# A change to a kernel

A Trainium2 kernel in raw Bass for eight cores. Each change is traced through the code before it is run; then its result is given, and at the end why.

## The inputs

From the reference program:

~~~python
D_MODEL = 1024
BATCH = 8
SEQ = 2048
DEPTH = 2
DEC_BATCH = 128
DEC_SEQ = 1
PAST_LEN = 16384
PAGE_SIZE = 128
N_MIXERS = 2
N_CONV_LAYERS = (DEPTH + 1) // 2
N_GMLP_LAYERS = DEPTH // 2
CONV_WIDTH = 31
CONV_CTX = CONV_WIDTH - 1
GMLP_CHUNK = 128
GMLP_WIDTH = 2 * D_MODEL
GMLP_GROUPS = 8
GMLP_GROUP_DIM = GMLP_WIDTH // GMLP_GROUPS
D_FF = -(-8 * D_MODEL // (3 * 256)) * 256
EPS = 1e-6
kernel_name = "hybrid_conformer_conv_chunk_gmlp_adaln_step"
def setup_inputs(seed: int = 0) -> dict:
    key = jax.random.key(seed)
    ks = iter(jax.random.split(key, 40))
    f32 = jnp.float32
    nrm = lambda shape, s: jax.random.normal(next(ks), shape, f32) * s
    gain = lambda shape: 1.0 + nrm(shape, 0.02)
    D, E, F, C, G = D_MODEL, GMLP_WIDTH, D_FF, GMLP_CHUNK, GMLP_GROUPS
    NA, NB = N_CONV_LAYERS, N_GMLP_LAYERS
    return {
        "x_prompt": nrm((BATCH, SEQ, D), 1.0),
        "x_sample": nrm((DEC_BATCH, DEC_SEQ, D), 1.0),
        "c_prompt": nrm((BATCH, D), 1.0),
        "c_sample": nrm((DEC_BATCH, D), 1.0),
        "state_conv": nrm((NA, DEC_BATCH, CONV_CTX, D), 0.5),
        "w_ada": nrm((DEPTH, D, 6 * D), 0.5 * D ** -0.5),
        "b_ada": nrm((DEPTH, 6 * D), 0.02),
        "norm_mix_g": gain((DEPTH, D)),
        "norm_ffn_g": gain((DEPTH, D)),
        "final_norm_g": gain((D,)),
        "conv_w_pw1": nrm((NA, D, 2 * D), D ** -0.5),
        "conv_b_pw1": nrm((NA, 2 * D), 0.02),
        "conv_w_dw": nrm((NA, CONV_WIDTH, D), CONV_WIDTH ** -0.5),
        "conv_b_dw": nrm((NA, D), 0.02),
        "conv_ln_g": gain((NA, D)),
        "conv_ln_b": nrm((NA, D), 0.02),
        "conv_w_pw2": nrm((NA, D, D), D ** -0.5),
        "conv_b_pw2": nrm((NA, D), 0.02),
        "gmlp_w_in": nrm((NB, D, 2 * E), D ** -0.5),
        "gmlp_b_in": nrm((NB, 2 * E), 0.02),
        "gmlp_ln_g": gain((NB, E)),
        "gmlp_ln_b": nrm((NB, E), 0.02),
        "gmlp_w_s": nrm((NB, G, C, C), C ** -0.5),
        "gmlp_b_s": gain((NB, G, C)),
        "gmlp_w_out": nrm((NB, E, D), E ** -0.5),
        "gmlp_b_out": nrm((NB, D), 0.02),
        "ffn_w_gate": nrm((DEPTH, D, F), D ** -0.5),
        "ffn_w_up": nrm((DEPTH, D, F), D ** -0.5),
        "ffn_w_down": nrm((DEPTH, F, D), F ** -0.5),
    }
~~~

## The kernel

This version passes the check below. Parts that the changes do not touch are left out, as marked.

~~~python
import contextlib
import numpy as np
import concourse.bass as bass
import concourse.mybir as mybir
from concourse.bass_utils import run_bass_kernel_spmd
F32 = mybir.dt.float32
BF16 = mybir.dt.bfloat16
I32 = mybir.dt.int32
AF = mybir.ActivationFunctionType
ALU = mybir.AluOpType
AX = mybir.AxisListType
NCORES = 8
D = 1024
KC = 8
SEQ = 2048
NT = 512
NTI = 4
NS = 16
E = 2048
EC = 16
FF = 2816
FCH = 22
CW = 31
CTX = 30
EPS = 1e-6
SLOT = 4096
NSLOT = 6
UNIT_CHUNKS = (4, 4, 4, 2, 4, 4)
NU = len(UNIT_CHUNKS)
PP_LAYOUT = [('nmg0', 8), ('nmg1', 8), ('nfg0', 8), ('nfg1', 8), ('fng', 8), ('bada0', 48), ('bada1', 48),
# ... lines 31 to 33 left out
PP_OFF = {}
# ... lines 35 to 38 left out
NPP = _o
NX = NS
SUBS = ((0, 0, 248, NX), (0, 248, 264, 0), (1, 0, NT, 0), (2, 0, NT, 0), (3, 0, NT, 0))
NSUB = len(SUBS)
LASTSUB = (1, 2, 3, 4)
def width(sub):
    return SUBS[sub][2] + SUBS[sub][3]
class Count:
    def __init__(self, known):
        self.sem = None
        self.n = 0
        self.known = known
        self.seen = {}
    def did(self, *key):
        self.n += 1
        self.seen[key] = self.n
        return self.sem, 1
    def landed(self, *key):
        self.n += 16
        self.seen[key] = self.n
        return self.sem, 16
    def mark(self, *key):
        self.seen[key] = self.n
    def at(self, *key):
        assert not self.known or key in self.known, key
        return self.sem, self.known.get(key, 1)
    def all(self):
        return self.sem, max(self.known.values(), default=1)
class Lane:
    def __init__(self, engine):
        self.engine = engine
        self.past = {}
    def wait_ge(self, sem, value):
        if self.past.get(sem.name, 0) < value:
            self.past[sem.name] = value
            self.engine.wait_ge(sem, value)
NORMS = {}
# ... lines 76 to 79 left out
    NORMS['g', _t] = dict(l=1, half=1, dst=33.5 if _t % 2 == 0 else 0, rs=71.5, tm=(73.5,), chunks=True)
    NORMS['h', _t] = dict(l=1, half=2, dst=(8, 33.5, 16.25, 24.25)[_t], rs=71.5, tm=(73.5,), chunks=False)
def weight_plan():
    def unit(l, u):
        return [('g', l, u), ('u', l, u), ('d', l, u)]
    p = [('ada', 0, j, h) for j in (1, 0) for h in (0, 1)] + [('pw1', h) for h in range(4)]
    p += [('ada', 0, j, h) for j in (2, 3, 4, 5) for h in (0, 1)]
    p += [('pw2', 0), ('pw2', 1)]
    a1 = [('ada', 1, j, h) for j in range(6) for h in (0, 1)]
    p += unit(0, 0) + a1[0:2] + unit(0, 1)
    for u in range(1, 5):
        p += a1[2 * u:2 * u + 2] + unit(0, u + 1)
    p += [('wv', h) for h in range(4)] + [('wu', 0, h) for h in range(4)]
    for t in range(NTI):
        if t:
            p += [('wu', t, h) for h in range(4)]
        if t == 0:
            p += a1[10:12]
        wo = [('wo', t, h) for h in range(4)]
        p += wo + unit(1, 0) if t == 2 else wo
    for u in range(1, NU):
        p += unit(1, u)
    return p
class Background:
    def __init__(self):
        self.q = []
    def add(self, tag, gen):
        self.q.append((tag, gen))
    def step(self, n=1):
        for _ in range(n):
            while self.q:
                if next(self.q[0][1], self) is self:
                    self.q.pop(0)
                    continue
                break
    def finish(self, tag):
        while any(t == tag for t, _ in self.q):
            for _ in self.q[0][1]:
                pass
            self.q.pop(0)
def stages():
    out = []
    emit = out.append
    bank_n = [0, 0]
    kept = set()
    bg = Background()
    def bank():
        while True:
            b = bank_n[0] % 8
            bank_n[0] += 1
            if b not in kept:
                return b
# ... lines 132 to 134 left out
    def pump(n=99):
        while plan and slots and n:
            n -= 1
            k, old = slots.pop(0)
            key = plan.pop(0)
            where[key] = k
            emit(('load', key, k, old))
    def free(key):
        emit(('free', key))
        slots.append((where[key], key))
        pump()
    def steps(g, n):
        for _ in range(n):
            next(g, None)
    def norm(nid):
        lag = len(NORMS[nid]['tm'])
        for a in (0, 4):
            emit(('nsq', nid, a))
            yield
        yield
        if nid in (('g', 1), ('h', 1), ('h', 2), ('h', 3)):
            yield
            yield
        emit(('nsum', nid, bank()))
        yield
        emit(('nrs', nid))
        yield
        for c in range(KC):
            if c >= lag:
                emit(('nfin', nid, c - lag))
            emit(('nst', nid, c))
            yield
        for c in range(KC - lag, KC):
            emit(('nfin', nid, c))
# ... lines 169 to 181 left out
    def sample_norm(nid):
        emit(('snsq', nid))
        yield
        yield
        emit(('sn', nid, bank()))
        yield
    def ada(l, j, h, b=None):
        emit(('ada', l, j, h, bank() if b is None else b))
        free(('ada', l, j, h))
        emit(('adat', l, j, h))
    def ffn_tile(l, u, sub, hid, place, tick):
        n = UNIT_CHUNKS[u]
        for hc in range(n):
            emit(('gu', l, u, sub, hc, bank(), bank(), hid, place))
            tick()
            if (l, u, sub, hc) == (1, NU - 1, NSUB - 1, 1):
                bg.step(1)
        if u == NU - 1 and sub == NSUB - 1:
            free(('g', l, u))
            free(('u', l, u))
            if l == 1:
                bg.finish(('fin', NTI - 2))
                emit(('lstart',))
                for h, m0 in ((0, 0), (0, 4), (1, 0)):
                    emit(('ldn', h, m0, [bank() for _ in range(4)], hid))
                emit(('lsum', 0, bank()))
                emit(('lrs', 0))
                emit(('ldn', 1, 4, [bank() for _ in range(4)], hid))
                emit(('lout', 0))
                emit(('lsum', 1, bank()))
                emit(('lrs', 1))
                emit(('lout', 1))
                return
        for m0 in (0, 4):
            banks = [bank() for _ in range(4)]
            emit(('dn', l, u, sub, m0, banks, hid))
            for mi in range(4):
                emit(('dnx', l, u, sub, m0 + mi, banks[mi], hid))
                if mi % 2 == 1:
                    tick()
    def ffn_phase(l, before=None, halves=(), last=None, done=()):
        it = 0
        for u in range(NU):
            if before is not None:
                before(u)
            lastu = u == NU - 1
            for sub in range(NSUB):
                t = SUBS[sub][0]
                if u == 0 and sub not in done:
                    bg.finish(('f' if l == 0 else 'h', t))
                if lastu and sub > 1 and last is not None:
                    last(t - 1)
                if u > 0 or sub not in done:
                    ffn_tile(l, u, sub, it % 2, 1, lambda: bg.step(1 if sub < 2 else 2))
                it += 1
                if t in (1, 2) and 2 * u + t - 1 < len(halves):
                    ada(*halves[2 * u + t - 1])
            for k in ('d',) if lastu else ('g', 'u', 'd'):
                free((k, l, u))
        if last is not None and l == 0:
            last(NTI - 1)
    def z_tile(t):
        for j in range(KC):
            emit(('z', t, j, bank(), bank()))
            yield
    un = [0]
    def taps(p):
        emit(('u', p, un[0] % 4))
        un[0] += 1
# ... lines 251 to 265 left out
    def ln_half(h):
        emit(('ln', h))
        kept.clear()
        yield
        def silu(c):
            emit(('silu', h, c))
            if c == 3:
                emit(('back', h, 0))
        for c in range(KC):
            emit(('lnc', h, c))
            if c > 0:
                silu(c - 1)
            yield
        silu(KC - 1)
        yield
    def finish_half(h):
        emit(('back', h, 1))
        emit(('again', h))
    def e_tile(t):
        for m in range(KC):
            emit(('e', t, m, bank()))
            yield
# ... lines 288 to 320 left out
    for _ in n0:
        pass
    halves = [(0, j, h) for j in (2, 3, 4, 5) for h in (0, 1)]
# ... lines 324 to 333 left out
    c0 = dw_half(0)
# ... lines 335 to 354 left out
    for _ in c0:
# ... lines 356 to 358 left out
    c1 = dw_half(1)
# ... lines 360 to 366 left out
    for _ in ln0:
        pass
    finish_half(0)
    steps(c1, 4)
    for h in range(4):
        free(('pw1', h))
    steps(c1, 4)
    emit(('csp',))
    e0, e1 = e_tile(0), e_tile(1)
    for k in range(4):
# ... lines 377 to 382 left out
                pass
    f0, f1 = norm(('f', 0)), norm(('f', 1))
    for k in range(4):
        steps(e1, (3, 3, 2, 0)[k])
        if k == 3:
            steps(f1, 1)
        steps(c1, 1)
        steps(f0, 4)
    for _ in c1:
        pass
    for _ in f0:
        pass
    steps(f1, 1)
    ln1 = ln_half(1)
    steps(ln1, 1)
    steps(f1, 3)
    ticks = [0]
    def tick():
        steps(f1, 1)
        if ticks[0] in (3, 5, 7, 8, 9, 11, 12, 13, 14):
            steps(ln1, 1)
        ticks[0] += 1
    ffn_tile(0, 0, 0, 0, 0, tick)
    ffn_tile(0, 0, 1, 1, 0, tick)
    for _ in ln1:
        pass
    finish_half(1)
    emit(('cssc',))
    ffn_tile(0, 0, 2, 0, 0, lambda: None)
    f2, f3 = norm(('f', 2)), norm(('f', 3))
    e2 = e_tile(2)
    steps(e2, 5)
    steps(f2, 1)
    for _ in e2:
        pass
    steps(f2, 1)
    e3 = e_tile(3)
    for n in (0, 3, 3, 3, 3, 0, 0, 0):
        steps(e3, 1)
        steps(f2, n)
# ... lines 423 to 427 left out
    def before(u):
        if 1 <= u <= 3:
            emit(('gset', u - 1, bank(), bank()) if u == 3 else ('gset', u - 1))
    def last0(t):
        if t in (0, 1):
            bg.add(('g', t), norm(('g', t)))
    ffn_phase(0, before, [(1, j, h) for j in range(5) for h in (0, 1)], last0, (0, 1, 2))
    bg.finish(('g', 0))
    def bank4():
        g = bank_n[1] % 2
        bank_n[1] += 1
        return 4 * g
    def v_tile(t):
        for q in range(4):
            emit(('v', t, q, bank4()))
            if t == 1 and q in (1, 2):
                ada(1, 5, q - 1, (bank_n[1] % 2) * 4 + 3)
# ... lines 445 to 476 left out
    def o_tile(t):
        ob = [bank(), bank()]
        if t == NTI - 1:
            for m in range(2):
                emit(('oa', t, m, ob[m]))
        for m in range(KC):
            emit(('o', t, m, ob[m] if m < 2 else bank()))
            if t == 0 and m % 2 == 1:
                emit(('so', m // 2, bank()))
            if m % 2 == 1:
                free(('wo', t, m // 2))
            bg.step(2 if t < NTI - 1 else 1)
    for _ in sample_norm('g'):
# ... lines 490 to 512 left out
    def last1(t):
        if t == 1:
            emit(('sfsq',))
            emit(('sfin', bank()))
        bg.add(('fin', t), final(t))
    ffn_phase(1, last=last1)
    return out
def build_program():
    first = lay_program(None)[1]
    return lay_program(first)[0]
def lay_program(known):
    nc = bass.Bass("TRN2", target_bir_lowering=False)
    def din(name, shape):
        return nc.dram_tensor(name, list(shape), F32, kind="ExternalInput").ap()
    def dout(name, shape):
        return nc.dram_tensor(name, list(shape), F32, kind="ExternalOutput").ap()
    def scratch(name, shape):
        return nc.dram_tensor(name, list(shape), BF16, kind="Internal").ap()
# ... lines 531 to 557 left out
    SCR = {(n, h): scratch("scr_%s%d" % (n, h), [128, 4096]) for n in ('wu', 'wo') for h in range(4)}
    def sb(name, shape, dt=F32):
        return nc.alloc_sbuf_tensor(name, list(shape), dt)
    X = sb("X", [128, KC, SEQ])
    XS = sb("XS", [128, KC, NS])[:, :, :]
    PP = sb("PP", [128, NPP])
    ONES = sb("ONESB", [128, 128], BF16)[:, :]
    CS = sb("CS", [128, KC, 1 + NS], BF16)[:, :, :]
    MOD = sb("MOD0", [128, 6, KC, 1 + NS])
    DER = sb("DER0", [128, 3, KC, 1 + NS])
    ZS = sb("ZS", [128, KC, NS])[:, :, :]
    VF = sb("VFs", [128, EC, NS])[:, :, :]
    ST2 = sb("ST2", [128, 3 * NS])
    HB1 = sb("HB1", [128, 8])
    ZL = sb("ZL", [128, KC, 32])
    WORK = (nc.sbuf_base + 31) // 32 * 32
    WEND = nc.sbuf_usable_end // 32 * 32
    TEMP = WEND - WORK - NSLOT * SLOT * 2
    PS = nc.alloc_psum_tensor("PS", [128, 8, 512], F32)
    made = {}
    def at(name, kb, shape, dt=F32):
        lo = int(kb * 1024)
        size = int(np.prod(shape[1:])) * (4 if dt == F32 else 2)
        assert lo % 32 == 0 and lo + size <= TEMP, (name, kb)
        if (name, lo) not in made:
            v = nc.alloc_sbuf_tensor_at("%s_%d" % (name, len(made)), list(shape), dt, offset=WORK + lo)
            made[name, lo] = v[tuple(slice(None) for _ in shape)]
        return made[name, lo]
    WNAME = {'ada': 'Wada', 'pw1': 'Wpw1', 'pw2': 'Wpw2', 'g': 'Wg', 'u': 'Wu', 'd': 'Wd', 'wv': 'Wv', 'wu': 'Wgu',
# ... lines 587 to 600 left out
    ORDER = stages()
    W = {}
    SLOT_OF = {}
    for st in ORDER:
# ... lines 605 to 610 left out
    def ppc(name, c):
        o, w = PP_OFF[name]
        return PP[:, o + c:o + c + 1]
    def ppv(name):
        o, w = PP_OFF[name]
        return PP[:, o:o + w]
    def xc(t, c):
        return X[:, c, t * NT:(t + 1) * NT]
    def x3(t, a=0, b=KC):
        return X[:, a:b, t * NT:(t + 1) * NT]
    def modcol(j, c):
        return MOD[:, j, c, 0:1]
    def mods(j):
        return MOD[:, j, :, 1:1 + NS]
    def dercol(j, c):
        return DER[:, j, c, 0:1]
    def ders(j):
        return DER[:, j, :, 1:1 + NS]
    o_w = PP_OFF['wdw'][0]
    WDW = PP[:, o_w:o_w + 248].rearrange("p (c k) -> p c k", c=KC)
    CIN = at("CIN", 62.5, [128, KC, 1 + NS])
    SG = at("SG", 16, [128, NT])
    ZT = at("ZT", 20, [128, 4, KC, 136], BF16)
    ZR = [at("ZR", kb, [128, 2, 4, KC, 136], BF16) for kb in (28.5, 45.5)]
    U = [at("U", 62.5 + 2.25 * i, [128, 9, 32, 4], BF16) for i in range(4)]
    YB = [at("YB", 71.5 + 2 * i, [128, NT], BF16) for i in range(2)]
    YQ = [at("YQ", 72.5 + 2 * i, [128, NT], BF16) for i in range(2)]
    WK = at("WK", 75.5, [128, 32, 9, 4], BF16)
    DE = at("DE", 77.75, [128, 32, 4], BF16)
    OQ = at("OQ", 78, [128, 128], BF16)
    CTXF = at("CTXF", 45.5, [128, KC, NS, CTX])
    SA = at("SA", 18, [128, 2 * KC, NS])
    YS = at("YS", 19, [128, KC, NS])
    HBS = at("HBS", 19.5, [128, KC, NS], BF16)
    BBS = at("BBS", 19.75, [128, KC, NS], BF16)
    BBR = [at("BBR", kb, [128, 4, KC, 256], BF16) for kb in (28.5, 45.5)]
    BBC = [[at("BBC", kb + 8 * k, [128, 4, 4, 256], BF16) for k in range(2)] for kb in (0, 28.5)]
    LN = [[at("LN", kb, [128, 256]) for kb in kbs] for kbs in ((78.25, 79.25, 80.25), (82.5, 83.5, 78.5))]
    TT = [at("TT", 78.5 + 2 * i, [128, NT]) for i in range(2)]
    TTS = at("TTS", 82.5, [128, KC, NS])
    HID = [[at("HID", kb, [128, 4, NT], BF16) for kb in kbs] for kbs in ((62.5, 66.5), (41.5, 45.5))]
    SGT = [[at("SGT", kb, [128, NT]) for kb in kbs] for kbs in ((70.5, 72.5), (49.5, 51.5))]
    SGS = [at("SGS", kb, [128, KC, NS]) for kb in (61.5, 32.5)]
    R = at("R", 57.5, [128, EC, 128])
    ROW = R[0:2, :, :].rearrange("p c t -> p (c t)")
    WT = at("WT", 65.5, [128, 8, 128], BF16)
    BVHL = at("BVHL", 67.5, [128, E], BF16)
    TRILB = at("TRILB", 75.5, [128, 128], BF16)
    VS = [at("V", kb, [128, E]) for kb in (8, 49.5)]
    VNB = at("VNB", 16.25, [128, 4, E], BF16)
    UMS = at("UMS", 32.5, [128, EC, NS], BF16)
    VBS = at("VBS", 84.25, [128, EC, NS], BF16)
    STT = [at("ST", 33.25 + 0.125 * i, [128, 32]) for i in range(2)]
    UM = at("UM", 41.5, [128, EC, NT], BF16)
    UF = [at("Uf", 75.5 + 2 * i, [128, NT]) for i in range(2)]
    MX = [at("MX", 79.5 + 2 * i, [128, NT]) for i in range(2)]
    FRS = at("fRS", 53.5, [128, NT])
    FSQ = at("fSQ", 57.5, [128, KC, NT], BF16)
    FRH = at("fRH", 53.5, [128, 2, NT // 2])
    FSH = at("fSH", 57.5, [128, 2, KC, NT // 2], BF16)
    def norm_out(nid):
        if nid in (('f', 0), ('h', 0)):
            return hf0(nid[0])[:, :, NX:NX + NT]
        return at("H" + nid[0], NORMS[nid]['dst'], [128, KC, NT], BF16)
    def hf0(half):
        return at("H" + half, NORMS[half, 0]['dst'], [128, KC, NX + NT], BF16)
    def norm_rs(nid):
        return at("RS" + nid[0], NORMS[nid]['rs'], [128, NT])
    def norm_tm(nid, c):
        tm = NORMS[nid]['tm']
        return at("TM" + nid[0], tm[c % len(tm)], [128, NT])
    SNORM = {'c': (HBS, ST2[:, 0:NS], SA[:, 0:KC, :], 0, 0),
# ... lines 683 to 687 left out
    HS = SNORM['g'][0]
    def vbuf(t, q):
        return VS[q % 2 if t == 0 else 0]
    def hf(l, sub):
        t, c0, n, ns = SUBS[sub]
        half = 'f' if l == 0 else 'h'
        if t:
            return norm_out((half, t))
        return hf0(half)[:, :, NX + c0 - ns:NX + c0 + n]
# ... lines 697 to 705 left out
    C = {n: Count((known or {}).get(n, {})) for n in names}
    PE, ACT, DVE, POOL = C['pe_done'], C['act_done'], C['dve_done'], C['pool_done']
    SLOTS = [C['slot%d' % k] for k in range(NSLOT)]
    def weights(key):
        return SLOTS[SLOT_OF[key]].at(key)
    def x_there(nid, c):
        l, t = nid
        if l == 'c':
            return C['x%d' % (c // 4)].at() if t == 0 else C['x%d' % (t + 1)].at()
        if l == 'f':
            return DVE.at('e', t, c)
        if l == 'g':
            return DVE.at('dnx', 0, NU - 1, LASTSUB[t], c)
        return DVE.at('o', t, c)
    def tensor(pe):
        empty = {}
        def fill(b, who):
            for w in empty.get(b, ()):
                pe.wait_ge(*w)
            empty[b] = who
        def group(out, pairs, start=True, stop=True):
            n = len(pairs)
            for i, (a, m) in enumerate(pairs):
                ins = pe.engine.matmul(out, lhsT=a, rhs=m, start=(start and i == 0), stop=(stop and i == n - 1))
            return ins
        for st in ORDER:
# ... lines 732 to 744 left out
            elif k == 'nsum':
                _, nid, b = st
                H = norm_out(nid)
# ... lines 748 to 756 left out
            elif k == 'z':
                _, t, j, bg, bv = st
                H = norm_out(('c', t))
# ... lines 760 to 829 left out
                    ins = group(PS[:, b, m * NS:(m + 1) * NS], [(w[:, kc, o:o + 128], BBS[:, kc, :]) for kc in range(KC)])
                ins.then_inc(*PE.did('se'))
            elif k == 'gu':
                _, l, u, sub, hc, b1, b2, hid, place = st
                H, n = hf(l, sub), width(sub)
                wg, wu = W['g', l, u], W['u', l, u]
                cols = slice(hc * 128, (hc + 1) * 128)
                half = 'f' if l == 0 else 'h'
                pe.wait_ge(*weights(('g', l, u)))
                fill(b1, [ACT.at('sg', l, u, sub, hc)])
                pe.wait_ge(*ACT.at('nfin', (half, SUBS[sub][0]), KC - 1))
                if SUBS[sub][3]:
                    pe.wait_ge(*DVE.at('sn', half))
                group(PS[:, b1, 0:n], [(wg[:, kc, cols], H[:, kc, :]) for kc in range(KC)]).then_inc(*PE.did('g', l, u, sub, hc))
                pe.wait_ge(*weights(('u', l, u)))
                fill(b2, [DVE.at('hid', l, u, sub, hc)])
                group(PS[:, b2, 0:n], [(wu[:, kc, cols], H[:, kc, :]) for kc in range(KC)]).then_inc(*PE.did('u', l, u, sub, hc))
            elif k == 'dn':
                _, l, u, sub, m0, banks, hid = st
                n, w = UNIT_CHUNKS[u], width(sub)
                wd, hd = W['d', l, u], HID[0 if (l, u) == (0, 0) and sub < 3 else 1][hid]
                pe.wait_ge(*weights(('d', l, u)))
                for mi in range(4):
                    m = m0 + mi
                    fill(banks[mi], [DVE.at('dnx', l, u, sub, m)])
                    pe.wait_ge(*DVE.at('hid', l, u, sub, n - 2))
                    group(PS[:, banks[mi], 0:w], [(wd[:, hc, m * 128:(m + 1) * 128], hd[:, hc, 0:w]) for hc in range(n - 1)],
                          stop=False)
            elif k == 'dnx':
                _, l, u, sub, m, b, hid = st
                n, w = UNIT_CHUNKS[u], width(sub)
                wd, hd = W['d', l, u], HID[0 if (l, u) == (0, 0) and sub < 3 else 1][hid]
                pe.wait_ge(*DVE.at('hid', l, u, sub, n - 1))
                group(PS[:, b, 0:w], [(wd[:, n - 1, m * 128:(m + 1) * 128], hd[:, n - 1, 0:w])],
                      start=False).then_inc(*PE.did('dnx', l, u, sub, m))
            elif k == 'gset' and st[1] == 2:
                for hb in range(2):
# ... lines 867 to 872 left out
            elif k == 'v':
                _, t, q, b0 = st
                H = norm_out(('g', t))
# ... lines 876 to 904 left out
            elif k == 'ug':
                _, t, c, b = st
                H = norm_out(('g', t))
# ... lines 908 to 980 left out
    def scalar(act):
        a = act.engine
        def root(rs, ps, key, scale):
            a.activation(out=rs, in_=ps, func=AF.Ln, bias=EPS, scale=scale).then_inc(*ACT.did(*key))
            act.wait_ge(*ACT.at(*key))
            return a.activation(out=rs, in_=rs, func=AF.Exp, scale=-0.5)
        for st in ORDER:
# ... lines 988 to 991 left out
            elif k == 'nsq':
# ... lines 993 to 1008 left out
                H = norm_out(nid)
                a.activation(out=H[:, c:c + 4, :], in_=x3(nid[1], c, c + 4), func=AF.Square).then_inc(*ACT.did('nsq', nid, c))
            elif k == 'nrs':
                nid = st[1]
                act.wait_ge(*PE.at('nsum', nid))
                if nid[1] > 0 and nid[0] != 'f':
                    act.wait_ge(*DVE.at('nst', (nid[0], nid[1] - 1), KC - 1))
                elif nid[0] == 'g':
                    act.wait_ge(*DVE.at('hid', 0, 0, 2, 3))
                elif nid[0] == 'h':
                    act.wait_ge(*DVE.at('sn', 'h'))
                elif nid == ('f', 1):
# ... lines 1021 to 1122 left out
                act.wait_ge(*PE.at('sln'))
                a.activation(out=BBS, in_=YS, func=AF.Silu).then_inc(*ACT.did('sln', 'silu'))
            elif k == 'gu':
                _, l, u, sub, hc, b1, b2, hid, place = st
                n = width(sub)
                act.wait_ge(*PE.at('g', l, u, sub, hc))
                if hc > 1:
                    act.wait_ge(*DVE.at('hid', l, u, sub, hc - 2))
                elif (l, u, sub) == (0, 0, 0):
                    act.wait_ge(*PE.at('st', 1, 15))
                elif (l, u, sub) == (0, 0, 3):
                    act.wait_ge(*C['bin2'].at())
                    act.wait_ge(*C['bin3'].at())
                elif (l, u, sub) == (1, 0, 0):
                    act.wait_ge(*PE.at('o', 3, KC - 1))
                else:
                    pu, ps = (u, sub - 1) if sub else (u - 1, NSUB - 1)
                    act.wait_ge(*DVE.at('hid', l, pu, ps, UNIT_CHUNKS[pu] - 2 + hc))
                a.activation(out=SGT[place][hc % 2][:, 0:n], in_=PS[:, b1, 0:n], func=AF.Silu).then_inc(*ACT.did('sg', l, u, sub, hc))
            elif k == 'v':
                _, t, q, b0 = st
# ... lines 1144 to 1215 left out
    def vector(dve):
        v = dve.engine
        def tt(out, in0, in1, op):
            return v.tensor_tensor(out=out, in0=in0, in1=in1, op=op)
        def ts(out, in0, s1, op0, s2=None, op1=None):
            if s2 is None:
                return v.tensor_scalar(out=out, in0=in0, scalar1=s1, scalar2=None, op0=op0)
            return v.tensor_scalar(out=out, in0=in0, scalar1=s1, scalar2=s2, op0=op0, op1=op1)
        def stt(out, in0, s, in1, op0, op1):
            return v.scalar_tensor_tensor(out=out, in0=in0, scalar=s, in1=in1, op0=op0, op1=op1)
        def step(ins, *key):
            ins.then_inc(*DVE.did(*key))
            dve.wait_ge(*DVE.at(*key))
        def wide(ap, n):
            return ap.unsqueeze(2).broadcast_to([128, n, NS])
        def deep(ap, n):
            return ap.unsqueeze(1).broadcast_to([128, n, NS])
        for st in ORDER:
# ... lines 1234 to 1392 left out
                step(tt(TTS, TTS, ders(1), ALU.add), 'se', 1)
                tt(XS, XS, TTS, ALU.add).then_inc(*DVE.did('se'))
            elif k == 'gu':
                _, l, u, sub, hc, b1, b2, hid, place = st
                n = width(sub)
                dve.wait_ge(*ACT.at('sg', l, u, sub, hc))
                dve.wait_ge(*PE.at('u', l, u, sub, hc))
                if hc == 0:
                    if hid_user[l, u, sub] is not None:
                        dve.wait_ge(*PE.at(*hid_user[l, u, sub]))
                    elif (l, u, sub) == (0, 0, 3):
                        dve.wait_ge(*C['bin2'].at())
                        dve.wait_ge(*C['bin3'].at())
                tt(HID[place][hid][:, hc, 0:n], SGT[place][hc % 2][:, 0:n], PS[:, b2, 0:n], ALU.mult).then_inc(*DVE.did('hid', l, u, sub, hc))
            elif k == 'dnx':
                _, l, u, sub, m, b, hid = st
                t, c0, n, ns = SUBS[sub]
                dve.wait_ge(*PE.at('dnx', l, u, sub, m))
                dve.wait_ge(*DVE.at('mod', l, 5, 1))
                dve.wait_ge(*(DVE.at('dnx', l, u - 1, sub, m) if u else DVE.at('e' if l == 0 else 'o', t, m)))
                if u == 0:
                    dve.wait_ge(*ACT.at('nsq', ('f' if l == 0 else 'h', t), 4))
                x, gs = xc(t, m)[:, c0:c0 + n], SGS[0 if (l, u) == (0, 0) else 1]
                ins = stt(x, PS[:, b, ns:ns + n], modcol(5, m), x, ALU.mult, ALU.add)
                if ns:
                    ins.then_inc(*DVE.did('dnp', l, u, sub, m))
# ... lines 1419 to 1424 left out
                if ns and m == KC - 1:
                    dve.wait_ge(*DVE.at('dnx', l, u, sub, m))
                    if u == 0:
                        dve.wait_ge(*ACT.at('snsq', 'f' if l == 0 else 'h'))
                    tt(XS, XS, gs, ALU.add).then_inc(*DVE.did('xs', l, u))
            elif k == 'gset':
                if st[1] == 0:
                    dve.wait_ge(*PE.at('dnx', 0, 0, 2, KC - 1))
                    v.memset(BVHL, 0.0).then_inc(*DVE.did('bv0'))
                elif st[1] == 1:
                    dve.wait_ge(*C['wst'].at())
# ... lines 1436 to 1542 left out
    def gpsimd(pool):
        g = pool.engine
        going = []
        def turn():
            if len(going) >= 3:
                pool.wait_ge(*going[-3])
        def begun(c, *key):
            going.append(c.at(*key))
        for st in ORDER:
# ... lines 1552 to 1560 left out
            elif k == 'load':
# ... lines 1562 to 1566 left out
                if old is not None:
                    pool.wait_ge(*PE.at('free', old))
                    if old[0] in ('wu', 'wo') and old[1] == 0:
                        pool.wait_ge(*C['keep%d' % ((0 if old[0] == 'wu' else 4) + old[2])].at())
                if key == ('g', 0, 0):
                    pool.wait_ge(*C['bin0'].at())
                    pool.wait_ge(*C['bin1'].at())
                turn()
                g.dma_start(out=W[key].rearrange("p a b -> p (a b)"), in_=src).then_inc(*SLOTS[slot].landed(key))
# ... lines 1576 to 1586 left out
            elif k == 'ln' and st[1]:
# ... lines 1588 to 1590 left out
                for c in range(KC):
                    y = X[:, c, h * 1024:(h + 1) * 1024].rearrange("p (b s) -> p b s", b=4)
                    pool.wait_ge(*ACT.at('yq', h, 2 * c + 1))
                    g.tensor_tensor(out=y, in0=y, in1=mean.unsqueeze(1).broadcast_to([128, 4, 256]),
                                    op=ALU.subtract).then_inc(*POOL.did('lnm', h, c))
            elif k == 'gset' and st[1] == 0:
                pool.wait_ge(*PE.at('dnx', 0, 0, 2, KC - 1))
                turn()
                g.dma_start(out=WT, in_=wsT_d[:, :, :]).then_inc(*C['wst'].landed())
                begun(C['wst'])
                pool.wait_ge(*ACT.at('nfin', ('f', 3), KC - 1))
                turn()
                g.dma_start(out=TRILB, in_=tril_d[:, :]).then_inc(*C['tril'].landed())
# ... lines 1604 to 1608 left out
    def sync(sp):
        s = sp.engine
        for st in ORDER:
# ... lines 1612 to 1636 left out
            elif k == 'back':
# ... lines 1638 to 1642 left out
                else:
                    sp.wait_ge(*C['bin0'].at())
                    sp.wait_ge(*C['bin1'].at())
                    sp.wait_ge(*ACT.at('nfin', ('f', 0), KC - 1))
                for b4 in range(4):
                    s.dma_start(out=BBC[h][half][32 * b4:32 * b4 + 32].rearrange("i q c s -> i q (c s)"),
                                in_=BBR[h][:, b4, 4 * half:4 * half + 4, :].rearrange("p c s -> p (c s)")
                                ).then_inc(*C['bin%d' % i].landed())
# ... lines 1651 to 1659 left out
            elif k == 'cssc':
                s.dma_start(out=cssc_d[:, :, :], in_=sc_d[:, 1:CTX, :]).then_inc(*C['cssc'].landed())
            elif k == 'gset' and st[1] < 2:
                if st[1] == 0:
                    sp.wait_ge(*PE.at('dnx', 0, 0, 2, KC - 1))
                    sp.wait_ge(*DVE.at('xs', 0, 0))
                    sp.wait_ge(*C['bin2'].at())
                    sp.wait_ge(*C['bin3'].at())
                    s.dma_start(out=ROW, in_=rw_d[0:2, 0:E]).then_inc(*C['row'].landed())
                else:
# ... lines 1670 to 1703 left out
    held = {}
    for st in ORDER:
# ... lines 1706 to 1717 left out
            sg_user[st[1], st[2]] = held.get('sg')
            held['sg'] = st[0:3]
        elif st[0] == 'gu' and st[4] == 0:
            l, u, t, hid, place = st[1], st[2], st[3], st[7], st[8]
            hid_user[l, u, t] = held.get((place, hid))
            held[place, hid] = ('dnx', l, u, t, KC - 1)
    with contextlib.ExitStack() as es:
        for n in names:
            C[n].sem = es.enter_context(nc.semaphore(n))
        block = es.enter_context(nc.Block())
        @block.tensor
        def _(e):
            tensor(Lane(e))
        @block.scalar
        def _(e):
            scalar(Lane(e))
        @block.vector
        def _(e):
            vector(Lane(e))
        @block.gpsimd
        def _(e):
            gpsimd(Lane(e))
        @block.sync
        def _(e):
            sync(Lane(e))
    return nc, {n: C[n].seen for n in names}
_NC_CACHE = {}
PERM = np.arange(128).reshape(32, 4).T.reshape(-1)
ORDER = (np.arange(NTI)[:, None] * NT + np.arange(NT).reshape(128, 4).T.reshape(1, -1)).reshape(-1)
def _cols(v):
    v = np.asarray(v, dtype=np.float32).reshape(-1, 128)
    return np.ascontiguousarray(v.T)
def kernel(x_prompt, x_sample, c_prompt, c_sample, state_conv, w_ada, b_ada, norm_mix_g, norm_ffn_g,
# ... lines 1751 to 1788 left out
    oq = np.ascontiguousarray(np.tile(np.eye(4, dtype=np.float32), (32, 32)))
# ... lines 1790 to 1798 left out
    f0 = 0
# ... lines 1800 to 1809 left out
        xs = np.ascontiguousarray(x_sample[i * NS:(i + 1) * NS, 0].reshape(NS, KC, 128).transpose(2, 1, 0))
# ... lines 1811 to 1821 left out
    R = res.results
# ... lines 1823 to 1835 left out
~~~

## The check

Each version is built for the chip and then run in the instruction-level simulator with its race detector on. The run must end, and the outputs must be finite and agree with the reference within bounds. A version can fail by a data race, a semaphore race, a deadlock, NaN or inf, wrong values, a read of memory that it has not written, or a refusal by the build. The simulator fills memory that was never written with NaN and refuses most reads of bytes that still belong to an earlier tile.

## Change 1, to the kernel above

~~~diff
--- before.py
+++ after.py
@@ -41,6 +41,13 @@
 SUBS = ((0, 0, 248, NX), (0, 248, 264, 0), (1, 0, NT, 0), (2, 0, NT, 0), (3, 0, NT, 0))
 NSUB = len(SUBS)
 LASTSUB = (1, 2, 3, 4)
+EARLY = 2
+def is_early(l, u, sub):
+    return l == 0 and u < EARLY and sub < 3
+def place_of(l, u, sub):
+    if not is_early(l, u, sub):
+        return 1
+    return 2 if (u, sub) in ((0, 0), (0, 1)) else 0
 def width(sub):
     return SUBS[sub][2] + SUBS[sub][3]
 class Count:
@@ -80,12 +87,14 @@
     NORMS['g', _t] = dict(l=1, half=1, dst=33.5 if _t % 2 == 0 else 0, rs=71.5, tm=(73.5,), chunks=True)
     NORMS['h', _t] = dict(l=1, half=2, dst=(8, 33.5, 16.25, 24.25)[_t], rs=71.5, tm=(73.5,), chunks=False)
 def weight_plan():
-    def unit(l, u):
-        return [('g', l, u), ('u', l, u), ('d', l, u)]
+    def unit(l, u, *early):
+        return [('g', l, u) + early, ('u', l, u) + early, ('d', l, u) + early]
     p = [('ada', 0, j, h) for j in (1, 0) for h in (0, 1)] + [('pw1', h) for h in range(4)]
     p += [('ada', 0, j, h) for j in (2, 3, 4, 5) for h in (0, 1)]
     p += [('pw2', 0), ('pw2', 1)]
     a1 = [('ada', 1, j, h) for j in range(6) for h in (0, 1)]
+    for u in range(EARLY):
+        p += unit(0, u, 'early')
     p += unit(0, 0) + a1[0:2] + unit(0, 1)
     for u in range(1, 5):
         p += a1[2 * u:2 * u + 2] + unit(0, u + 1)
@@ -189,10 +198,10 @@
         emit(('ada', l, j, h, bank() if b is None else b))
         free(('ada', l, j, h))
         emit(('adat', l, j, h))
-    def ffn_tile(l, u, sub, hid, place, tick):
+    def ffn_tile(l, u, sub, hid, tick):
         n = UNIT_CHUNKS[u]
         for hc in range(n):
-            emit(('gu', l, u, sub, hc, bank(), bank(), hid, place))
+            emit(('gu', l, u, sub, hc, bank(), bank(), hid))
             tick()
             if (l, u, sub, hc) == (1, NU - 1, NSUB - 1, 1):
                 bg.step(1)
@@ -219,7 +228,7 @@
                 emit(('dnx', l, u, sub, m0 + mi, banks[mi], hid))
                 if mi % 2 == 1:
                     tick()
-    def ffn_phase(l, before=None, halves=(), last=None, done=()):
+    def ffn_phase(l, before=None, halves=(), last=None):
         it = 0
         for u in range(NU):
             if before is not None:
@@ -227,12 +236,12 @@
             lastu = u == NU - 1
             for sub in range(NSUB):
                 t = SUBS[sub][0]
-                if u == 0 and sub not in done:
+                if u == 0 and not is_early(l, u, sub):
                     bg.finish(('f' if l == 0 else 'h', t))
                 if lastu and sub > 1 and last is not None:
                     last(t - 1)
-                if u > 0 or sub not in done:
-                    ffn_tile(l, u, sub, it % 2, 1, lambda: bg.step(1 if sub < 2 else 2))
+                if not is_early(l, u, sub):
+                    ffn_tile(l, u, sub, it % 2, lambda: bg.step(1 if sub < 2 else 2))
                 it += 1
                 if t in (1, 2) and 2 * u + t - 1 < len(halves):
                     ada(*halves[2 * u + t - 1])
@@ -367,10 +376,10 @@
     for _ in ln0:
         pass
     finish_half(0)
-    steps(c1, 4)
+    steps(c1, 3)
     for h in range(4):
         free(('pw1', h))
-    steps(c1, 4)
+    steps(c1, 3)
     emit(('csp',))
     e0, e1 = e_tile(0), e_tile(1)
     for k in range(4):
@@ -383,40 +392,42 @@
                 pass
     f0, f1 = norm(('f', 0)), norm(('f', 1))
     for k in range(4):
-        steps(e1, (3, 3, 2, 0)[k])
-        if k == 3:
-            steps(f1, 1)
+        steps(e1, 2)
+        steps(f0, 4)
         steps(c1, 1)
-        steps(f0, 4)
-    for _ in c1:
-        pass
     for _ in f0:
         pass
-    steps(f1, 1)
     ln1 = ln_half(1)
-    steps(ln1, 1)
-    steps(f1, 3)
     ticks = [0]
-    def tick():
+    def early_tick():
+        k = ticks[0]
+        ticks[0] += 1
+        if k < 6:
+            steps(c1, 1)
+            if k == 5:
+                steps(f1, 3)
+                steps(ln1, 1)
+            return
         steps(f1, 1)
-        if ticks[0] in (3, 5, 7, 8, 9, 11, 12, 13, 14):
+        if k >= 14 and k % 2 == 0 or k >= 24:
             steps(ln1, 1)
-        ticks[0] += 1
-    ffn_tile(0, 0, 0, 0, 0, tick)
-    ffn_tile(0, 0, 1, 1, 0, tick)
+    ffn_tile(0, 0, 0, 0, early_tick)
+    ffn_tile(0, 0, 1, 1, early_tick)
+    ffn_tile(0, 0, 2, 0, early_tick)
+    for k in ('g', 'u', 'd'):
+        free((k, 0, 0, 'early'))
+    emit(('cssc',))
+    ffn_tile(0, 1, 0, 1, early_tick)
     for _ in ln1:
         pass
     finish_half(1)
-    emit(('cssc',))
-    ffn_tile(0, 0, 2, 0, 0, lambda: None)
+    ffn_tile(0, 1, 1, 0, early_tick)
+    e2, e3 = e_tile(2), e_tile(3)
+    steps(e2, 4)
     f2, f3 = norm(('f', 2)), norm(('f', 3))
-    e2 = e_tile(2)
-    steps(e2, 5)
-    steps(f2, 1)
-    for _ in e2:
-        pass
-    steps(f2, 1)
-    e3 = e_tile(3)
+    ffn_tile(0, 1, 2, 1, lambda: (steps(e2, 1), steps(f2, 1)))
+    for k in ('g', 'u', 'd'):
+        free((k, 0, 1, 'early'))
     for n in (0, 3, 3, 3, 3, 0, 0, 0):
         steps(e3, 1)
         steps(f2, n)
@@ -431,7 +442,7 @@
     def last0(t):
         if t in (0, 1):
             bg.add(('g', t), norm(('g', t)))
-    ffn_phase(0, before, [(1, j, h) for j in range(5) for h in (0, 1)], last0, (0, 1, 2))
+    ffn_phase(0, before, [(1, j, h) for j in range(5) for h in (0, 1)], last0)
     bg.finish(('g', 0))
     def bank4():
         g = bank_n[1] % 2
@@ -648,9 +659,9 @@
     LN = [[at("LN", kb, [128, 256]) for kb in kbs] for kbs in ((78.25, 79.25, 80.25), (82.5, 83.5, 78.5))]
     TT = [at("TT", 78.5 + 2 * i, [128, NT]) for i in range(2)]
     TTS = at("TTS", 82.5, [128, KC, NS])
-    HID = [[at("HID", kb, [128, 4, NT], BF16) for kb in kbs] for kbs in ((62.5, 66.5), (41.5, 45.5))]
-    SGT = [[at("SGT", kb, [128, NT]) for kb in kbs] for kbs in ((70.5, 72.5), (49.5, 51.5))]
-    SGS = [at("SGS", kb, [128, KC, NS]) for kb in (61.5, 32.5)]
+    HID = [[at("HID", kb, [128, 4, NT], BF16) for kb in kbs] for kbs in ((62.5, 66.5), (41.5, 45.5), (32.5, 36.5))]
+    SGT = [[at("SGT", kb, [128, NT]) for kb in kbs] for kbs in ((70.5, 72.5), (49.5, 51.5), (40.5, 42.5))]
+    SGS = [at("SGS", kb, [128, KC, NS]) for kb in (28.5, 61.5, 32.5)]
     R = at("R", 57.5, [128, EC, 128])
     ROW = R[0:2, :, :].rearrange("p c t -> p (c t)")
     WT = at("WT", 65.5, [128, 8, 128], BF16)
@@ -706,6 +717,8 @@
     C = {n: Count((known or {}).get(n, {})) for n in names}
     PE, ACT, DVE, POOL = C['pe_done'], C['act_done'], C['dve_done'], C['pool_done']
     SLOTS = [C['slot%d' % k] for k in range(NSLOT)]
+    def wkey(k, l, u, sub):
+        return (k, l, u, 'early') if is_early(l, u, sub) else (k, l, u)
     def weights(key):
         return SLOTS[SLOT_OF[key]].at(key)
     def x_there(nid, c):
@@ -830,25 +843,27 @@
                     ins = group(PS[:, b, m * NS:(m + 1) * NS], [(w[:, kc, o:o + 128], BBS[:, kc, :]) for kc in range(KC)])
                 ins.then_inc(*PE.did('se'))
             elif k == 'gu':
-                _, l, u, sub, hc, b1, b2, hid, place = st
+                _, l, u, sub, hc, b1, b2, hid = st
                 H, n = hf(l, sub), width(sub)
-                wg, wu = W['g', l, u], W['u', l, u]
+                kg, ku = wkey('g', l, u, sub), wkey('u', l, u, sub)
+                wg, wu = W[kg], W[ku]
                 cols = slice(hc * 128, (hc + 1) * 128)
                 half = 'f' if l == 0 else 'h'
-                pe.wait_ge(*weights(('g', l, u)))
+                pe.wait_ge(*weights(kg))
                 fill(b1, [ACT.at('sg', l, u, sub, hc)])
                 pe.wait_ge(*ACT.at('nfin', (half, SUBS[sub][0]), KC - 1))
                 if SUBS[sub][3]:
                     pe.wait_ge(*DVE.at('sn', half))
                 group(PS[:, b1, 0:n], [(wg[:, kc, cols], H[:, kc, :]) for kc in range(KC)]).then_inc(*PE.did('g', l, u, sub, hc))
-                pe.wait_ge(*weights(('u', l, u)))
+                pe.wait_ge(*weights(ku))
                 fill(b2, [DVE.at('hid', l, u, sub, hc)])
                 group(PS[:, b2, 0:n], [(wu[:, kc, cols], H[:, kc, :]) for kc in range(KC)]).then_inc(*PE.did('u', l, u, sub, hc))
             elif k == 'dn':
                 _, l, u, sub, m0, banks, hid = st
                 n, w = UNIT_CHUNKS[u], width(sub)
-                wd, hd = W['d', l, u], HID[0 if (l, u) == (0, 0) and sub < 3 else 1][hid]
-                pe.wait_ge(*weights(('d', l, u)))
+                kd = wkey('d', l, u, sub)
+                wd, hd = W[kd], HID[place_of(l, u, sub)][hid]
+                pe.wait_ge(*weights(kd))
                 for mi in range(4):
                     m = m0 + mi
                     fill(banks[mi], [DVE.at('dnx', l, u, sub, m)])
@@ -858,7 +873,7 @@
             elif k == 'dnx':
                 _, l, u, sub, m, b, hid = st
                 n, w = UNIT_CHUNKS[u], width(sub)
-                wd, hd = W['d', l, u], HID[0 if (l, u) == (0, 0) and sub < 3 else 1][hid]
+                wd, hd = W[wkey('d', l, u, sub)], HID[place_of(l, u, sub)][hid]
                 pe.wait_ge(*DVE.at('hid', l, u, sub, n - 1))
                 group(PS[:, b, 0:w], [(wd[:, n - 1, m * 128:(m + 1) * 128], hd[:, n - 1, 0:w])],
                       start=False).then_inc(*PE.did('dnx', l, u, sub, m))
@@ -1014,7 +1029,7 @@
                 if nid[1] > 0 and nid[0] != 'f':
                     act.wait_ge(*DVE.at('nst', (nid[0], nid[1] - 1), KC - 1))
                 elif nid[0] == 'g':
-                    act.wait_ge(*DVE.at('hid', 0, 0, 2, 3))
+                    act.wait_ge(*DVE.at('hid', 0, EARLY - 1, 2, 3))
                 elif nid[0] == 'h':
                     act.wait_ge(*DVE.at('sn', 'h'))
                 elif nid == ('f', 1):
@@ -1123,21 +1138,21 @@
                 act.wait_ge(*PE.at('sln'))
                 a.activation(out=BBS, in_=YS, func=AF.Silu).then_inc(*ACT.did('sln', 'silu'))
             elif k == 'gu':
-                _, l, u, sub, hc, b1, b2, hid, place = st
-                n = width(sub)
+                _, l, u, sub, hc, b1, b2, hid = st
+                n, place = width(sub), place_of(l, u, sub)
                 act.wait_ge(*PE.at('g', l, u, sub, hc))
-                if hc > 1:
-                    act.wait_ge(*DVE.at('hid', l, u, sub, hc - 2))
-                elif (l, u, sub) == (0, 0, 0):
+                if sgt_user[l, u, sub, hc] is not None:
+                    act.wait_ge(*DVE.at('hid', *sgt_user[l, u, sub, hc]))
+                elif place == 2:
+                    act.wait_ge(*C['bin0'].at())
+                    act.wait_ge(*C['bin1'].at())
+                elif place == 0:
                     act.wait_ge(*PE.at('st', 1, 15))
-                elif (l, u, sub) == (0, 0, 3):
+                else:
                     act.wait_ge(*C['bin2'].at())
                     act.wait_ge(*C['bin3'].at())
-                elif (l, u, sub) == (1, 0, 0):
+                if (l, u, sub, hc) == (1, 0, 0, 0):
                     act.wait_ge(*PE.at('o', 3, KC - 1))
-                else:
-                    pu, ps = (u, sub - 1) if sub else (u - 1, NSUB - 1)
-                    act.wait_ge(*DVE.at('hid', l, pu, ps, UNIT_CHUNKS[pu] - 2 + hc))
                 a.activation(out=SGT[place][hc % 2][:, 0:n], in_=PS[:, b1, 0:n], func=AF.Silu).then_inc(*ACT.did('sg', l, u, sub, hc))
             elif k == 'v':
                 _, t, q, b0 = st
@@ -1393,14 +1408,19 @@
                 step(tt(TTS, TTS, ders(1), ALU.add), 'se', 1)
                 tt(XS, XS, TTS, ALU.add).then_inc(*DVE.did('se'))
             elif k == 'gu':
-                _, l, u, sub, hc, b1, b2, hid, place = st
-                n = width(sub)
+                _, l, u, sub, hc, b1, b2, hid = st
+                n, place = width(sub), place_of(l, u, sub)
                 dve.wait_ge(*ACT.at('sg', l, u, sub, hc))
                 dve.wait_ge(*PE.at('u', l, u, sub, hc))
                 if hc == 0:
                     if hid_user[l, u, sub] is not None:
                         dve.wait_ge(*PE.at(*hid_user[l, u, sub]))
-                    elif (l, u, sub) == (0, 0, 3):
+                    elif place == 2:
+                        dve.wait_ge(*C['bin0'].at())
+                        dve.wait_ge(*C['bin1'].at())
+                    elif place == 0:
+                        dve.wait_ge(*PE.at('st', 1, 15))
+                    else:
                         dve.wait_ge(*C['bin2'].at())
                         dve.wait_ge(*C['bin3'].at())
                 tt(HID[place][hid][:, hc, 0:n], SGT[place][hc % 2][:, 0:n], PS[:, b2, 0:n], ALU.mult).then_inc(*DVE.did('hid', l, u, sub, hc))
@@ -1412,7 +1432,7 @@
                 dve.wait_ge(*(DVE.at('dnx', l, u - 1, sub, m) if u else DVE.at('e' if l == 0 else 'o', t, m)))
                 if u == 0:
                     dve.wait_ge(*ACT.at('nsq', ('f' if l == 0 else 'h', t), 4))
-                x, gs = xc(t, m)[:, c0:c0 + n], SGS[0 if (l, u) == (0, 0) else 1]
+                x, gs = xc(t, m)[:, c0:c0 + n], SGS[u if l == 0 and u < EARLY else 2]
                 ins = stt(x, PS[:, b, ns:ns + n], modcol(5, m), x, ALU.mult, ALU.add)
                 if ns:
                     ins.then_inc(*DVE.did('dnp', l, u, sub, m))
@@ -1429,7 +1449,7 @@
                     tt(XS, XS, gs, ALU.add).then_inc(*DVE.did('xs', l, u))
             elif k == 'gset':
                 if st[1] == 0:
-                    dve.wait_ge(*PE.at('dnx', 0, 0, 2, KC - 1))
+                    dve.wait_ge(*PE.at('dnx', 0, EARLY - 1, 2, KC - 1))
                     v.memset(BVHL, 0.0).then_inc(*DVE.did('bv0'))
                 elif st[1] == 1:
                     dve.wait_ge(*C['wst'].at())
@@ -1568,7 +1588,7 @@
                     pool.wait_ge(*PE.at('free', old))
                     if old[0] in ('wu', 'wo') and old[1] == 0:
                         pool.wait_ge(*C['keep%d' % ((0 if old[0] == 'wu' else 4) + old[2])].at())
-                if key == ('g', 0, 0):
+                if key == ('g', 0, 0, 'early'):
                     pool.wait_ge(*C['bin0'].at())
                     pool.wait_ge(*C['bin1'].at())
                 turn()
@@ -1594,7 +1614,7 @@
                     g.tensor_tensor(out=y, in0=y, in1=mean.unsqueeze(1).broadcast_to([128, 4, 256]),
                                     op=ALU.subtract).then_inc(*POOL.did('lnm', h, c))
             elif k == 'gset' and st[1] == 0:
-                pool.wait_ge(*PE.at('dnx', 0, 0, 2, KC - 1))
+                pool.wait_ge(*PE.at('dnx', 0, EARLY - 1, 2, KC - 1))
                 turn()
                 g.dma_start(out=WT, in_=wsT_d[:, :, :]).then_inc(*C['wst'].landed())
                 begun(C['wst'])
@@ -1644,6 +1664,8 @@
                     sp.wait_ge(*C['bin0'].at())
                     sp.wait_ge(*C['bin1'].at())
                     sp.wait_ge(*ACT.at('nfin', ('f', 0), KC - 1))
+                    sp.wait_ge(*PE.at('dnx', 0, 0, 1, KC - 1))
+                    sp.wait_ge(*DVE.at('xs', 0, 0))
                 for b4 in range(4):
                     s.dma_start(out=BBC[h][half][32 * b4:32 * b4 + 32].rearrange("i q c s -> i q (c s)"),
                                 in_=BBR[h][:, b4, 4 * half:4 * half + 4, :].rearrange("p c s -> p (c s)")
@@ -1661,8 +1683,8 @@
                 s.dma_start(out=cssc_d[:, :, :], in_=sc_d[:, 1:CTX, :]).then_inc(*C['cssc'].landed())
             elif k == 'gset' and st[1] < 2:
                 if st[1] == 0:
-                    sp.wait_ge(*PE.at('dnx', 0, 0, 2, KC - 1))
-                    sp.wait_ge(*DVE.at('xs', 0, 0))
+                    sp.wait_ge(*PE.at('dnx', 0, EARLY - 1, 2, KC - 1))
+                    sp.wait_ge(*DVE.at('xs', 0, EARLY - 1))
                     sp.wait_ge(*C['bin2'].at())
                     sp.wait_ge(*C['bin3'].at())
                     s.dma_start(out=ROW, in_=rw_d[0:2, 0:E]).then_inc(*C['row'].landed())
@@ -1718,9 +1740,16 @@
             sg_user[st[1], st[2]] = held.get('sg')
             held['sg'] = st[0:3]
         elif st[0] == 'gu' and st[4] == 0:
-            l, u, t, hid, place = st[1], st[2], st[3], st[7], st[8]
+            l, u, t, hid = st[1], st[2], st[3], st[7]
+            place = place_of(l, u, t)
             hid_user[l, u, t] = held.get((place, hid))
             held[place, hid] = ('dnx', l, u, t, KC - 1)
+    sgt_user = {}
+    for st in ORDER:
+        if st[0] == 'gu':
+            i = place_of(*st[1:4]), st[4] % 2
+            sgt_user[st[1:5]] = held.get(('sgt', i))
+            held['sgt', i] = st[1:5]
     with contextlib.ExitStack() as es:
         for n in names:
             C[n].sem = es.enter_context(nc.semaphore(n))
~~~

### Trace

1. The hunks, in order.
- `EARLY`, `is_early`, `place_of`: units 0 and 1 of layer 0 run subs 0 to 2 early. Place 2 serves (0,0) and (0,1), place 0 the other early tiles, place 1 the rest.
- `weight_plan`: six 'early' loads come after pw2.
- `ffn_tile` and `ffn_phase`: the `place` and `done` arguments go.
- Schedule: c1, f1, ln1 and e2 are stepped from ticks inside the early tiles.
- `HID`, `SGT`, `SGS`: a third place at 32.5, 36.5, 40.5 and 42.5 KB; SGS at 28.5, 61.5, 32.5.
- PE: `wkey` and `place_of` choose weights and HID.
- ACT: `sgt_user` waits; the g-norm wait moves to unit 1.
- DVE: hid waits, the SGS index, the BVHL wait.
- Pool and sync: the early load wait, gset waits, and two more waits on back(1).
- `sgt_user` is computed from ORDER.

2. Do the new place-2 bytes collide with BBR[0]? BBR[0] is 4*8*256*2 = 16 KiB, 28.5 to 44.5. HID takes 32.5 to 40.5, SGT 40.5 to 44.5, SGS[0] 28.5 to 29. The SGT writer first waits `C['bin0']` and `C['bin1']`, and the DVE writer of HID does the same, so the copies out of BBR[0] have landed. SGS[0] is written later on the DVE queue, behind those waits. Later BBC[1] overwrites the area; sync waits `PE.at('dnx', 0, 0, 1, KC - 1)` and `DVE.at('xs', 0, 0)`. Both readers are covered.

3. Place 0 overlays U (62.5 to 71.5) and YB/YQ. Its first users, SGT of (0,0,2) for hc 0 and 1, have no earlier holder and take `PE.at('st', 1, 15)`; HID[0][0] and HID[0][1] take the same wait on DVE. SGS[1] at 61.5 lies in the tail of ZR[1] (17 KiB from 45.5), and DVE reaches it after that wait too.

4. Does gset 0 still find dead bytes? ROW (57.5 to 65.5) covers SGS[1] and part of HID. It waits `dnx(0,1,2,7)` and `xs(0,1)`. BVHL and WT wait that dnx as well. The g-norm's rs at 71.5 waits hid(0,1,2,3), the last of four chunks of unit 1. These are consistent.

5. Weight slots: with pw2 holding two, the four freed pw1 slots take g, u and d of early unit 0 and g of unit 1. Freeing unit 0 brings u and d of early unit 1 and late g(0,0). No early tile needs a weight that lies behind one not yet freed. How a four-part key becomes `src` is left out; nothing rests on it here.

6. Next, the emission order of f1 against the tiles. A tile reads f-norm output: gu on PE waits `ACT.at('nfin', (half, SUBS[sub][0]), KC - 1)`. For subs 0 and 1 that is f0, emptied by `for _ in f0: pass` beforehand. For sub 2, `SUBS[2][0]` is 1, so it is f1, chunk 7. Is all of f1 emitted before the first gu of (0,0,2)?

7. Steps of `norm(('f', 1))`: step 1 emits nsq 0, step 2 nsq 4, step 3 is the bare `yield`. The double yield for g and h does not apply. Step 4 emits nsum, step 5 nrs. Steps 6 to 13 emit nst for c = 0 to 7, each with `nfin` of c - lag when c >= lag. lag is `len(NORMS[nid]['tm'])`, at least 1 since `norm_tm` takes `c % len(tm)`; so inside the loop the highest nfin is 7 - lag, at most 6. nfin 7 comes only from the loop after it, which runs on step 14.

8. Ticks per early tile: one after each of four gu, then in each of two m0 passes one after mi = 1 and mi = 3. That is 4 + 4 = 8. Tile (0,0,0) gives k = 0 to 7, tile (0,0,1) gives k = 8 to 15. Tile (0,0,2) emits `('gu', 0, 0, 2, 0, ...)` and only then calls tick with k = 16.

9. f1 steps by tick: for k < 6 f1 does not move, except that k = 5 runs `steps(f1, 3)`, steps 1 to 3. k = 6 is step 4 (nsum), k = 7 step 5 (nrs), k = 8 to 15 are steps 6 to 13. Step 14 falls on k = 16. The removed lines had advanced f1 by 1 + 1 + 3 = 5 steps before any tick, so it ended at tick 8, well before the third tile; no printed line now drains f1 between tile 1 and tile 2.

10. Consequence on each engine. Every engine function walks `for st in ORDER`, in emission order. ACT meets gu(0,0,2,0) before stage nfin(f1,7). There it executes `act.wait_ge(*PE.at('g', 0, 0, 2, 0))`. PE raises that only after `pe.wait_ge(*ACT.at('nfin', ('f', 1), 7))`, which precedes the gate matmul. That wait's value is ACT's count at nfin(f1,7), later than sg(0,0,2,0) in ACT's own stream. ACT waits for PE, and PE for an ACT instruction queued behind ACT's wait.

11. Could another increment meet PE's wait? act_done is raised only by ACT, whose stream is stopped at that point; the overview page of the Trainium skill says each engine has its own instruction stream and program counter and that engines synchronize only through semaphores, so nothing skips ahead. Could the Lane cache drop the wait? It does so only when PE has already waited for an equal or higher act_done value, and such a value would need a later stage. The ACT branch body for nfin is left out, but the wait names ACT's own counter and the stage named 'nfin' is where that key is emitted. The cycle closes on those facts.

12. Remaining places. The c1 count is in dw_half, which is left out; six tick steps must finish it before `ln`, and that is not decided here. f2 is emptied further on, past the block. e2's four steps then eight ticks cover its eight chunks.

13. Weighing: the buffer overlays and moved waits close on printed lines. The fault is one tick: nfin(f1,7) is emitted after the first gu that needs it, making a PE-ACT cycle that holds on every schedule and raises no value error first. The forecast is that the run never ends, with PE and ACT stopped at the third early tile.

Verdict before the run: it deadlocks (chance of passing: 4 in 100).

### Result

The version deadlocked.

~~~text
DeadlockException: Deadlock detected!
simulate(): machine quiescent with 5 timeline(s) still parked — deadlock:
  Core 0: ACT waits for PE, PE waits for ACT.
  Core 0: ACT is stuck at I-12251 (EventSemaphore, just before kernel.py:1156): pe_done (Sem100) is 199 and must be >= 200. PE I-2577 (Matmult, kernel.py:742) would add 1, but comes 8 instructions after I-2569, where PE is stuck; 1177 more instructions would add to it.
  Core 0: PE is stuck at I-2569 (EventSemaphore, just before kernel.py:742): act_done (Sem101) is 246 and must be >= 249. ACT I-12252 (Activation, kernel.py:1156) would add 1, but comes 1 instruction after I-12251, where ACT is stuck; 519 more instructions would add to it.
  Core 0: DVE is stuck at I-14239 (EventSemaphore, just before kernel.py:1234): act_done (Sem101) is 246 and must be >= 247. ACT I-12252 (Activation, kernel.py:1156) would add 1, but comes 1 instruction after I-12251, where ACT is stuck; 519 more instructions would add to it.
  Core 0: PL is stuck at I-17371 (EventSemaphore, just before kernel.py:1595): pe_done (Sem100) is 199 and must be >= 215. PE I-2577 (Matmult, kernel.py:742) would add 1, but comes 8 instructions after I-2569, where PE is stuck; 1177 more instructions would add to it.
  Core 0: SP is stuck at I-17684 (EventSemaphore, just after kernel.py:1681): act_done (Sem101) is 246 and must be >= 256. ACT I-12252 (Activation, kernel.py:1156) would add 1, but comes 1 instruction after I-12251, where ACT is stuck; 519 more instructions would add to it.
~~~

## Trying a fix

Steps 9 and 10 found it: PE needs act_done 249 (nfin(f1,7)) and ACT needs pe_done 200; the first ACT increment missing is sg(0,0,2,0). Drain f1 before tile three. The same slip likely recurs in tile (0,1,2): nsq(f2,4) precedes e(2,7), so e2 needs a longer lead.

~~~diff
--- before.py
+++ after.py
@@ -414,4 +414,6 @@
     ffn_tile(0, 0, 0, 0, early_tick)
     ffn_tile(0, 0, 1, 1, early_tick)
+    for _ in f1:
+        pass
     ffn_tile(0, 0, 2, 0, early_tick)
     for k in ('g', 'u', 'd'):
@@ -424,5 +426,5 @@
     ffn_tile(0, 1, 1, 0, early_tick)
     e2, e3 = e_tile(2), e_tile(3)
-    steps(e2, 4)
+    steps(e2, 6)
     f2, f3 = norm(('f', 2)), norm(('f', 3))
     ffn_tile(0, 1, 2, 1, lambda: (steps(e2, 1), steps(f2, 1)))
~~~

Every nfin of f1 now precedes the first gu of the third tile. With six e2 chunks emitted ahead, the first two ticks emit chunks 6 and 7, and nsq(f2,4) follows both; its probable wait no longer reaches forward past later gu stages. The early-tile interleaving otherwise stays. The risk is a hidden buffer overlap or missing wait of the f norms in the left-out lines, since f2 now runs beside place 0. A pass is likelier than not. Chance of passing: 72 in 100.

The patched version passed the check.

The run confirms that the cycle at the third early tile is gone, without a chip run. Draining f1 cures it, since step 14 of f1 is now emitted before that tile's first `gu`. The `steps(e2, 6)` hunk moves two e2 chunks ahead of tile (0,1,2). It guesses at the left-out `nsq` waits; no run tested it alone, so the second fault is not proven.

## Why change 1 failed

The rule comes from the code: each engine walks `ORDER` in sequence, so a wait must not depend on a stage that another engine reaches only after passing a wait for something that the blocked engine does after its own wait. Before the change, five steps of f1 were issued ahead of any tick, which put `nfin` 7 inside the second tile.

A chip would hang too: the Trainium skill's hang guide names unsatisfiable semaphore waits as a cause.

The trace in hindsight. The forecast was right, by the right cause. Steps 6 to 10 decided it, and they hold.

Step 12 looked too briefly at the tick that advances e2 and f2 together. Its second call emits `nsq` 4 of f2 when only e2 chunks 0 to 5 are out. If ACT waits there for later chunks, DVE's e work for them lies behind `hid` work that needs ACT: a second cycle is then likely. The failing run stopped before that tile, the `nsq` waits are left out, and the patched version changed both places at once, so it is not shown. Before the change all of e2 was issued ahead of f2's second step. Step 12 left the c1 count open, as its code is left out; step 5 left `src` open.

To carry over. When a generator is advanced by ticks inside another stage, count its steps up to the emission the next consumer waits for, and check that this emission precedes the consumer in the shared order, or that nothing it needs sits behind a wait for the consumer, since each engine runs that order in sequence.
